# A change to a kernel

A Trainium2 kernel in raw Bass. Each change is traced through the code before it is run; then its result is given, and at the end why.

## The inputs

From the reference program:

~~~python
D_MODEL = 1024
BATCH = 1
SEQ = 256
DEPTH = 2
HEAD_DIM = 64
GROUP_HEADS = 4
GROUP_WIDTH = GROUP_HEADS * HEAD_DIM
N_GROUPS = 4
MIX_WIDTH = N_GROUPS * GROUP_WIDTH
ROPE_THETA = 10000.0
EPS = 1e-6
Q_BLOCK = 128
NEG = -1e30
MLA_Q_RANK = 192
MLA_KV_RANK = 128
MLA_NOPE = 64
MLA_ROPE = 32
MLA_V = 64
MLA_QK = MLA_NOPE + MLA_ROPE
SWA_KV_HEADS = 2
WINDOW = 128
MOBA_BLOCK = 256
MOBA_TOPK = 3
D_FF = 2816
CONV_WIDTH = 3
PLE_DIM = 256
SB_COLS = 3 * GROUP_WIDTH
MLA_COLS = MLA_Q_RANK + MLA_KV_RANK + MLA_ROPE
SWA_COLS = GROUP_WIDTH + 2 * SWA_KV_HEADS * HEAD_DIM
MOBA_COLS = 3 * GROUP_WIDTH
OFF_SB = 0
OFF_MLA = OFF_SB + SB_COLS
OFF_SWA = OFF_MLA + MLA_COLS
OFF_MOBA = OFF_SWA + SWA_COLS
N_IN = OFF_MOBA + MOBA_COLS
kernel_name = 'hybrid_parallel_head_groups_block'
_drawn_inputs = setup_inputs
def setup_inputs(seed: int = 0) -> dict:
    key = jax.random.key(seed)
    ks = jax.random.split(key, 32)
    f32 = jnp.float32
    def nrm(k, shape, fan_in):
        return jax.random.normal(k, shape, f32) * (fan_in ** -0.5)
    def gain(k, shape):
        return 1.0 + 0.05 * jax.random.normal(k, shape, f32)
    L = DEPTH
    return {
        'x': jax.random.normal(ks[0], (BATCH, SEQ, D_MODEL), f32),
        'p': jax.random.normal(ks[1], (DEPTH, BATCH, SEQ, PLE_DIM), f32),
        'positions': jnp.tile(jnp.arange(SEQ, dtype=jnp.int32)[None, :], (BATCH, 1)),
        'attn_norm': gain(ks[2], (L, D_MODEL)),
        'w_in': nrm(ks[3], (L, D_MODEL, N_IN), D_MODEL),
        'mla_q_norm': gain(ks[4], (L, MLA_Q_RANK)),
        'mla_w_uq': nrm(ks[5], (L, MLA_Q_RANK, GROUP_HEADS * MLA_QK), MLA_Q_RANK),
        'mla_kv_norm': gain(ks[6], (L, MLA_KV_RANK)),
        'mla_w_ukv': nrm(ks[7], (L, MLA_KV_RANK, GROUP_HEADS * (MLA_NOPE + MLA_V)), MLA_KV_RANK),
        'mla_q_gain': gain(ks[8], (L, MLA_QK)),
        'mla_k_gain': gain(ks[9], (L, MLA_QK)),
        'swa_q_gain': gain(ks[10], (L, HEAD_DIM)),
        'swa_k_gain': gain(ks[11], (L, HEAD_DIM)),
        'swa_sinks': 0.5 * jax.random.normal(ks[12], (L, GROUP_HEADS), f32),
        'moba_q_gain': gain(ks[13], (L, HEAD_DIM)),
        'moba_k_gain': gain(ks[14], (L, HEAD_DIM)),
        'group_norm': gain(ks[15], (L, MIX_WIDTH)),
        'w_o': nrm(ks[16], (L, MIX_WIDTH, D_MODEL), MIX_WIDTH * 2 * DEPTH),
        'ffn_norm': gain(ks[17], (L, D_MODEL)),
        'w_up': nrm(ks[18], (L, D_MODEL, 2 * D_FF), D_MODEL),
        'conv_w': nrm(ks[19], (L, CONV_WIDTH, 2 * D_FF), CONV_WIDTH),
        'conv_b': 0.01 * jax.random.normal(ks[20], (L, 2 * D_FF), f32),
        'w_down': nrm(ks[21], (L, D_FF, D_MODEL), D_FF * 2 * DEPTH),
        'ple_proj': nrm(ks[22], (L, PLE_DIM, D_MODEL), PLE_DIM * 2 * DEPTH),
        'ple_gate': nrm(ks[23], (L, D_MODEL, D_MODEL), D_MODEL),
    }
def setup_inputs(seed=0):
    import zlib
    import numpy as np
    out = dict(_drawn_inputs(seed))
    spreads = {}
    factors = {'mla_q_norm': 4.667,
     'mla_q_gain': 4.278,
     'mla_k_gain': 4.526,
     'swa_q_gain': 4.066,
     'swa_k_gain': 4.485,
     'swa_sinks': 64.0,
     'moba_q_gain': 4.8,
     'moba_k_gain': 4.567,
     'conv_b': 8.0}
    for name, (base, spread) in spreads.items():
        noise = np.random.default_rng([zlib.crc32(name.encode()), seed]).standard_normal(out[name].shape)
        drawn = base * np.exp(spread * noise) if base else spread * noise
        out[name] = __import__('jax').numpy.asarray(drawn.astype(out[name].dtype))
    for name, factor in factors.items():
        out[name] = (out[name] * factor).astype(out[name].dtype)
    return out
~~~

## The kernel

This version passes the check below. Parts that the changes do not touch are left out, as marked.

~~~python
from contextlib import ExitStack
import numpy as np
import concourse.bass as bass
from concourse import mybir
F32 = mybir.dt.float32
F32R = mybir.dt.float32r
BF16 = mybir.dt.bfloat16
I32 = mybir.dt.int32
ALU = mybir.AluOpType
ACT = mybir.ActivationFunctionType
AX = mybir.AxisListType
P = 128
D = 1024
SEQ = 256
DEPTH = 2
TT = SEQ // P
KT = D // P
H = 4
HD = 64
GW = H * HD
# ... lines 21 to 29 left out
OFF_SB, OFF_MLA = 0, 3 * GW
OFF_SWA = OFF_MLA + QR + KVR + PE_DIM
# ... lines 32 to 38 stand in the diff
S_KVN = S_QN + QR
S_SINK = S_KVN + KVR
S_ALL = S_SINK + H
RING = 3
# ... lines 43 to 49 left out
WO_ROWS = [(0, 2), (2, 2), (6, 1), (7, 1), (4, 2)]
# ... lines 51 to 79 left out
ST_X = _cols(8)
ST_L = _cols(8)
# ... lines 82 to 90 left out
RDEN = _cols(8)
ST_G = _cols(16)
# ... lines 93 to 100 stand in the diff
    "scores_ready": 9, "softmax_bias": 9, "sink_arg": 3,
    "sink_exp": 1, "probs_ready": 24, "probs_T": 9, "pt_ready": 9, "pv_ready": 4,
    "group_out": 4, "group_sq": 8, "group_done": 4, "sb_z": 3, "sb_abs": 3, "sb_exp": 3,
    "sb_log": 3, "sb_soft": 3, "sb_minus": 3, "sb_probs": 3, "groups_T": 4, "mix_ready": 4, "mix_low": 4,
    "wo_done": 3, "x_mid": 4, "tap2": 4 * STEPS, "tap1": 4 * STEPS, "conv_done": 4 * STEPS,
# ... lines 106 to 112 stand in the diff
EVEN_ODD = ((slice(0, HD), slice(0, H, 2)), (slice(HD, P), slice(1, H, 2)))
LOW_HIGH = ((slice(0, HD), slice(0, 2)), (slice(HD, P), slice(2, H)))
# ... lines 115 to 117 left out
AT_START, AT_MIDDLE, AT_GATE = (4, 5, 6, 7), (4, 6, 5, 7), (4, 5, 6, 7)
PROJ_BANKS = (4, 6, 5, 7)
def part_heads(order, part):
    if part == 1:
# ... lines 122 to 128 stand in the diff
            return ctx.enter_context(nc.sbuf_tensor(name, shape, dt))
        def sem(name):
            return ctx.enter_context(nc.semaphore(name))
# ... lines 132 to 136 left out
        hn = sb("hn", [P, TT, D])
        hT = sb("hT", [P, KT, SEQ])
        hT_h = sb("hT_h", [P, KT, SEQ], F32R)
        hT_l = sb("hT_l", [P, KT, SEQ], F32R)
# ... lines 141 to 147 stand in the diff
        p_sb = sb("p_sb", [P, TT, PLE])
        conv = sb("conv", [P, 4, 2 * FT])
        ident = sb("ident", [P, P])
# ... lines 151 to 154 left out
        neg_ones = sb("neg_ones", [P, P])
# ... lines 156 to 164 left out
        pr = sb("pr", [P, 2, TT, 512])
# ... lines 166 to 168 left out
        tmp = sb("tmp", [P, 1024])
# ... lines 170 to 172 left out
        qk_sb = sb("qk_sb", [P, H + 2, SEQ])
        v_moba = sb("v_moba", [P, TT, GW])
        v_swa = sb("v_swa", [P, TT, 2 * HD])
        v_sb = sb("v_sb", [P, TT, GW])
# ... lines 177 to 181 left out
        ps = ctx.enter_context(nc.psum_tensor("ps", [P, 8, 512], F32))
# ... lines 183 to 195 left out
        raw_landed = [sem(f"raw_landed{n}") for n in range(DEEP)]
        h_made = sem("h_made")
        l_made = sem("l_made")
        ffn_l_made = sem("ffn_l_made")
# ... lines 200 to 205 stand in the diff
        rope_done = sem("rope_done")
        dve_step, pool_step = sem("dve_step"), sem("pool_step")
        F = {name: sem(name) for name in PER_LAYER}
        block = ctx.enter_context(nc.Block())
        def load_small(eng, layer):
            eng.dma_start(sg[:], small_gains[layer].partition_broadcast(P)
                          ).then_inc(F["sg_landed"], 16)
            eng.dma_start(uq[:, 0, :], w_uq[layer][0:P, :]).then_inc(F["uq_landed"], 16)
            eng.dma_start(uq[0:QR - P, 1, :], w_uq[layer][P:QR, :]
                          ).then_inc(F["uq2_landed"], 16)
            eng.dma_start(ukv[:], w_ukv[layer]).then_inc(F["ukv_landed"], 16)
            eng.dma_start(conv_raw[:], conv_rows[layer]).then_inc(F["conv_landed"], 16)
        def before(layer):
            return {name: layer * count for name, count in PER_LAYER.items()}
# ... lines 220 to 222 left out
        def stat(a, n=1):
            return st[:, a:a + n]
        def per_head(ap, width):
            return ap.unsqueeze(2).broadcast_to([P, ap.shape[1], width])
        def unit_done(eng, layer, u, turn=0):
            eng.wait_ge(w_used, turn * 6 + (layer * UNITS + u + 1 + RING))
# ... lines 229 to 235 left out
        @block.sync
# ... lines 237 to 244 stand in the diff
                    slot, k = u % DEEP, src.shape[1]
                    if layer or u >= DEEP:
                        sp.wait_ge(w_used, turn * 6 + (layer * UNITS + u - DEEP + 1 + RING))
                    sp.dma_start(raw[:, slot, 0:COLS[u]].rearrange("p (k n) -> p k n", k=k),
                                 src).then_inc(raw_landed[slot], 16)
                def rows(w, k, n):
# ... lines 251 to 254 left out
                def load_down(s, u, turn=0):
                    load(w_down[layer][bass.ds(s * 256, 256), :].rearrange(
# ... lines 257 to 263 stand in the diff
                load(rows(ple_proj, 0, 2), U_PROJ)
# ... lines 265 to 287 left out
        def _(pool):
# ... lines 289 to 314 left out
            for layer in range(DEPTH):
# ... lines 316 to 353 left out
                def make_tables():
                    for i, c in enumerate((S_SWAQ, S_SWAK, S_MOBAQ, S_MOBAK)):
                        def gain(a, n):
                            return sg[:, a:a + n].unsqueeze(1).broadcast_to([P, TT, n])
                        for o, table, g in (
# ... lines 359 to 361 left out
                            last = pool.tensor_tensor(o, table, g, ALU.mult)
                    last.then_inc(F["tables"], 1)
                pool.wait_ge(F["sums_ready"], base["sums_ready"] + 1)
                mean(ST_L, 2, QR)
                chained(mean(ST_L + 2, 2, KVR))
                inverse_root(ST_L, 4).then_inc(F["roots"], 1)
# ... lines 368 to 371 left out
                pool.wait_ge(F["sums_ready"], base["sums_ready"] + 2)
# ... lines 373 to 380 left out
                for n in range(4):
# ... lines 382 to 388 stand in the diff
                    for u in range(U_LOOP, U_LOOP + 6):
# ... lines 390 to 395 left out
        @block.scalar
# ... lines 397 to 402 stand in the diff
                                      accum_out=stat(ST_X + i))
            for i in range(4):
                act.wait_ge(x_landed[i // 2], 16)
                x_square(i).then_inc(F["x_squared"], 1)
            for layer in range(DEPTH):
                base = before(layer)
                def high(u, turn=0):
# ... lines 410 to 412 left out
                    last = u - RING
                    while last in WHOLE:
                        last -= RING
                    act.wait_ge(w_used, turn * 6 + (layer * UNITS + last + 1 + RING))
                    act.activation(wh[:, u % RING, 0:n], raw[:, slot, 0:n], ACT.Copy
                                   ).then_inc(h_made, 1)
# ... lines 419 to 436 stand in the diff
                    else:
                        act.wait_ge(F["pv_ready"], base["pv_ready"] + 1)
                    for part in parts:
                        act.wait_ge(F["softmax_bias"], base["softmax_bias"] + PARTS * g + part + 1)
# ... lines 441 to 459 left out
                def group_mix(n):
                    g = GROUP_ORDER[n]
# ... lines 462 to 514 stand in the diff
                    copied(pr[:, 0, t, :], ps[:, 5 + 2 * t, :], "lat_T", 2, "mla_up_ready")
                act.wait_ge(F["mla_up_ready"], base["mla_up_ready"] + 4)
                act.wait_ge(F["sums_ready"], base["sums_ready"] + 1)
                act.activation(rot[:, :, 0:H * QK], mq.rearrange("p t h n -> p t (h n)"),
                               ACT.Square).then_inc(F["squared"], 1)
                act.wait_ge(F["conv_T"], base["conv_T"] + 1)
                for t in range(TT):
                    act.activation(
# ... lines 523 to 529 stand in the diff
                    c = slice(b * 512, (b + 1) * 512)
# ... lines 531 to 537 left out
                for b in range(3):
                    c = slice(b * 512, (b + 1) * 512)
                    act.wait_ge(F["sb_exp"], base["sb_exp"] + b + 1)
# ... lines 541 to 547 stand in the diff
                high(8)
# ... lines 549 to 555 left out
                for b in range(3):
                    c = slice(b * 512, (b + 1) * 512)
                    act.wait_ge(F["sb_minus"], base["sb_minus"] + b + 1)
# ... lines 559 to 572 stand in the diff
                exps(0, RS_MLA, DENS[0])
                group_mix(0)
                for t in range(TT):
# ... lines 576 to 579 left out
                    copied(qk_moba[:, H:H + 2, t * P:(t + 1) * P],
                           ps[:, t, 256:512].rearrange("p (k n) -> p k n", k=2),
# ... lines 582 to 588 stand in the diff
                for t in range(TT):
                    for rows, heads in LOW_HIGH:
                        copied(qk_swa[rows, heads, t * P:(t + 1) * P],
# ... lines 592 to 601 left out
                act.activation(stat(SNK, 8), stat(SNK, 8), ACT.Exp).then_inc(F["sink_exp"], 1)
# ... lines 603 to 666 left out
        def _(pe):
            pe.sem_inc(w_used, RING)
            pe.wait_ge(consts_made, 12)
            for layer in range(DEPTH):
                base = before(layer)
                def unit(u, turn=0):
# ... lines 673 to 680 left out
                def split_product(dst, a_h, a_l, b_h, b_l, start, stop):
                    pe.matmul(dst, a_h, b_h, start=start, stop=False, skip_group_check=True)
                    pe.matmul(dst, a_h, b_l, start=False, stop=False, skip_group_check=True)
                    return pe.matmul(dst, a_l, b_h, start=False, stop=stop,
                                     skip_group_check=True)
# ... lines 686 to 693 stand in the diff
                        if u in WHOLE:
                            mm = pe.matmul(o, hT[:, k, tok], raw[:, slot, c], start=k == 0,
                                           stop=k == KT - 1, skip_group_check=True)
                        else:
                            mm = split_product(o, hT_h[:, k, tok], hT_l[:, k, tok],
                                               wh[:, high, c], wl[:, slot, c], k == 0,
                                               k == KT - 1)
                    if t == TT - 1 and i == n - 1:
                        mm.then_inc(w_used, 1)
# ... lines 703 to 714 left out
                def x_T(src, banks, ready, free=None, quarters=range(4)):
                    for k in quarters:
# ... lines 717 to 723 stand in the diff
                                              src[:, t, c:c + P], ident[:])
                        mm.then_inc(F["xT_ready"], 1)
                def wide(u, n, k0, act_h, act_l, first, last, name=None, turn=0):
# ... lines 727 to 739 left out
                def scores(g, q, k, prev_mask, order=PAIRED):
                    def tile_0(heads):
                        for h in heads:
                            o = ps[:, 4, h * P:(h + 1) * P]
                            pe.matmul(o, q(h)[:, 0:P], k(h)[:, 0:P], start=(h == 0), stop=False,
                                      skip_group_check=True)
# ... lines 746 to 771 left out
                def pv(g, v, bank, order=PAIRED):
                    for part in range(PARTS):
                        pe.wait_ge(F["pt_ready"], base["pt_ready"] + PARTS * g + part + 1)
# ... lines 775 to 780 left out
                        for i, h in enumerate(order[part:part + 2]):
                            for k in range(TT):
                                c = PART_COLS[part].start + i * 256 + k * P
                                mm = pe.matmul(ps[:, bank, 256 + h * HD:256 + (h + 1) * HD],
# ... lines 785 to 796 stand in the diff
                project_T(M_SB_Q, 2)
                for a in range(4):
# ... lines 799 to 804 stand in the diff
                        mm = pe.transpose(ps[:, 6, k * 256 + t * P:k * 256 + (t + 1) * P],
                                          p_sb[:, t, k * P:(k + 1) * P], ident[:])
# ... lines 807 to 814 left out
                if layer == 0:
                    pe.wait_ge(consts_made, 16)
                pe.wait_ge(F["uq_landed"], base["uq_landed"] + 16)
                pe.wait_ge(F["uq2_landed"], base["uq2_landed"] + 16)
                pe.wait_ge(F["ukv_landed"], base["ukv_landed"] + 16)
                pe.wait_ge(F["cT_ready"], base["cT_ready"] + 2)
                pe.wait_ge(F["conv_ready"], base["conv_ready"] + 1)
# ... lines 822 to 865 left out
                for b in range(2):
                    for j in range(2):
# ... lines 868 to 872 left out
                        mm = pe.matmul(o[:, P:256], neg_ones[:],
                                       sb_sp[:, 1024 + h * P:1024 + (h + 1) * P], start=False,
                                       stop=True, skip_group_check=True)
                    mm.then_inc(F["sb_minus"], 1)
                pe.matmul(ps[:, 6, :], neg_tri[:], sb_sp[:, 1024:1536], start=False, stop=True,
# ... lines 878 to 884 stand in the diff
                        o = ps[:, 7, t * 256 + h * HD:t * 256 + (h + 1) * HD]
# ... lines 886 to 902 left out
                def project_out(n, banks=range(4)):
# ... lines 904 to 907 left out
                    for b in banks:
# ... lines 909 to 912 left out
                        if last and b == 0:
# ... lines 914 to 919 left out
                            for k, c in enumerate(cols):
                                mm = pe.matmul(ps[:, b, :], act_l[:, k0 % 2 + k, tok], wh[:, high, c],
                                               start=False, stop=k == m - 1,
                                               skip_group_check=True)
# ... lines 924 to 936 left out
                for t in range(TT):
                    for j in range(4):
# ... lines 939 to 945 stand in the diff
                project_tile(M_MOBA_V, 1, (2, 3), 0, part=range(0, 4))
# ... lines 947 to 952 left out
                pe.wait_ge(F["v_ready"], base["v_ready"] + 6)
# ... lines 954 to 991 left out
                pe.wait_ge(F["mix_ready"], base["mix_ready"] + 4)
# ... lines 993 to 999 stand in the diff
                        if half == 0:
                            if not (isinstance(s, int) and s < 1):
                                pe.wait_ge(F["conv_done"], base["conv_done"] + (s - 1) * 4)
                        for j in range(2):
# ... lines 1004 to 1006 left out
                            if first and half == 0 and j == 0:
                                pe.wait_ge(F["xT_low"], base["xT_low"] + 5)
                                for k, c in enumerate(cols):
                                    if k % 4 == 0:
                                        pe.wait_ge(F["xT_high"], base["xT_high"] + 7 + k // 4)
# ... lines 1012 to 1015 left out
                                for k, c in enumerate(cols):
                                    if k % 4 == 0:
                                        pe.wait_ge(F["xT_low"], base["xT_low"] + 7 + k // 4)
# ... lines 1019 to 1087 left out
        def _(dve):
# ... lines 1089 to 1118 left out
            def rope_tables():
# ... lines 1120 to 1122 left out
                for a in range(2):
                    dve.tensor_copy(rope_c32[:, :, a * 16:(a + 1) * 16], rope_c[:, :, 0:32:2])
                    last = dve.tensor_copy(rope_s32[:, :, a * 16:(a + 1) * 16],
# ... lines 1126 to 1138 stand in the diff
                    for k in quarters:
# ... lines 1140 to 1147 stand in the diff
                        return ap[:, :, c:c + n * HD].rearrange("p t (h n) -> p t h n", h=n)
                    src, r, o = view(pr[:, 1]), view(rot), view(tmp2)
                    last = tt(r, src, gc[:, i].unsqueeze(2).broadcast_to([P, TT, n, HD]), ALU.mult)
                    for a in range(2):
                        last = tt(o[:, :, :, a * w:(a + 1) * w],
# ... lines 1153 to 1156 left out
                def rotated(kh, name):
                    if kh == H:
                        tt(rot[:], rot[:], tmp2, ALU.add).then_inc(F[name], 1)
# ... lines 1160 to 1228 left out
                def divided(n, bank, den, pv_n):
                    dve.wait_ge(F["pv_ready"], base["pv_ready"] + pv_n)
                    chained(dve.reciprocal(stat(RDEN, 8), stat(den, 8)))
                    tt(out_heads(n), ps[:, bank, :].rearrange("p (t h n) -> p t h n", t=TT, h=H),
                       stat(RDEN, 8).rearrange("p (t h) -> p t h", t=TT).unsqueeze(3)
                       .broadcast_to([P, TT, H, HD]), ALU.mult).then_inc(F["group_out"], 1)
                def group_norm(n):
                    dve.wait_ge(F["roots"], base["roots"] + 7 + n)
                    c = GROUP_ORDER[n] * GW
                    for t in range(TT):
                        last = stt(hn[:, t, c:c + GW], hn[:, t, c:c + GW],
                                   stat(ST_G + 4 * n + 2 + t),
# ... lines 1241 to 1258 stand in the diff
                dve.wait_ge(F["squared"], base["squared"] + 2)
                for a, c, w in ((ST_L, 0, QR), (ST_L + 2, QR, KVR), (ST_PE, QR + KVR, PE_DIM)):
                    last = dve.tensor_reduce(stat(a, 2), rot[:, :, c:c + w], AX.X, ALU.add)
                sums_made(last, 1)
                def rope32(o, src, scratch, shape):
# ... lines 1264 to 1270 left out
                    for a in range(2):
                        last = tt(two[(*at, slice(a * 16, a * 16 + 16))],
# ... lines 1273 to 1283 left out
                dve.wait_ge(F["roots"], base["roots"] + 3)
                for t in range(TT):
                    for j, (c, w, g) in enumerate(((0, QR, S_QN), (QR, KVR, S_KVN))):
                        v = pr[:, 0, t, c:c + w]
                        last = stt(v, v, stat(ST_L + 4 + 2 * j + t), sg[:, g:g + w], ALU.mult,
# ... lines 1289 to 1297 stand in the diff
                                  rot[:, :, 0:H * QK].rearrange("p t (h n) -> p t h n", n=QK),
# ... lines 1299 to 1309 left out
                dve.wait_ge(F["roots"], base["roots"] + 4)
# ... lines 1311 to 1370 left out
                def add_to_x(name, unit, done):
                    for b in range(4):
# ... lines 1373 to 1375 left out
                        else:
# ... lines 1377 to 1383 stand in the diff
                    bank = 4 + 2 * par
                    for tap, name, before in ((1, "tap1", "tap2"), (0, "conv_done", "tap1")):
                        d = 2 - tap
                        for i in range(4):
# ... lines 1388 to 1390 left out
                            dve.wait_ge(F[before], base[before] + s * 4 + (2 * half + 2 if tap else i + 1))
                            stt(o, ps[:, bank + half, j * 256:j * 256 + SEQ - d],
                                conv[:, tap, f], o, ALU.mult, ALU.add).then_inc(F[name], 1)
# ... lines 1394 to 1396 left out
                    tt(g, g, cv[par][:, 2:4, :], ALU.mult).then_inc(F["prod"], 1)
# ... lines 1398 to 1407 left out
                for b in range(4):
                    t, c = quarter(b)
                    dve.wait_ge(F["sigmoid"], base["sigmoid"] + b + 1)
                    tt(hn[:, t, c], pp[b], hn[:, t, c], ALU.mult
# ... lines 1412 to 1421 stand in the diff
    import concourse.bacc as bacc
# ... lines 1423 to 1428 stand in the diff
    taps = a["conv_w"].reshape(DEPTH, 3, 2 * FT, P).transpose(0, 2, 1, 3)
# ... lines 1430 to 1436 stand in the diff
    nc = bacc.Bacc("TRN2", target_bir_lowering=False, num_devices=1,
# ... lines 1438 to 1444 left out
~~~

## The check

Each version is built for the chip and then run in the instruction-level simulator with its race detector on. The run must end, and the outputs must be finite and agree with the reference within bounds. A version can fail by a data race, a semaphore race, a deadlock, NaN or inf, wrong values, a read of memory that it has not written, or a refusal by the build. The simulator fills memory that was never written with NaN and refuses most reads of bytes that still belong to an earlier tile.

## Change 1, to the kernel above

~~~diff
--- before.py
+++ after.py
@@ -32,7 +32,7 @@
 OFF_MOBA = OFF_SWA + GW + 2 * 2 * HD
 MLA_COLS = QR + KVR + PE_DIM
 SB, MLA, SWA, MOBA = range(4)
-G_ATTN, G_FFN, G_GROUP = 0, D, 2 * D
+G_FFN, G_GROUP = 0, D
 S_SWAQ, S_SWAK, S_MOBAQ, S_MOBAK = 0, 64, 128, 192
 S_MLAQ, S_MLAK = 256, 256 + QK
 S_QN = S_MLAK + QK
@@ -93,8 +93,8 @@
 ST_ALL = _at[0]
 GROUP_ORDER = [SB, MLA, MOBA, SWA]
 PER_LAYER = {
-    "x_squared": 8, "roots": 12, "hn_ready": 8, "xT_ready": 12, "hT_act": 2, "hT_dve": 2,
-    "xT_high": 12, "xT_low": 12, "pr_ready": 7, "squared": 7, "sums_ready": 4, "ssk_ready": 1,
+    "x_squared": 8, "roots": 12, "hn_ready": 4, "xT_ready": 12, "hT_ready": 4, "diag_made": 1, "row_root": 1,
+    "xT_high": 12, "xT_low": 12, "pr_ready": 8, "squared": 7, "sums_ready": 4, "ssk_ready": 1,
     "lat_done": 2, "lat_T": 2, "cT_ready": 2, "mla_up": 2, "mla_up_ready": 4, "v_ready": 6,
     "mla_qk": 2, "mla_T": 2, "mT_ready": 4, "conv_T": 1, "conv_ready": 1, "moba_qk": 1,
     "moba_T": 2, "mobaT_ready": 6, "swa_qk": 1, "swa_T": 2, "swaT_ready": 6, "sbT_ready": 3,
@@ -106,7 +106,7 @@
     "silu": STEPS, "prod": STEPS, "g_high": STEPS, "g_low": STEPS, "p_T": 1, "pT_ready": 1,
     "proj_done": 3, "pp_ready": 4, "down_done": 3, "x_mlp": 4, "gate_ready": 3, "sigmoid": 4, "ple_term": 4,
     "x_done": 4, "tables": 1, "sg_landed": 16, "uq_landed": 16, "uq2_landed": 16,
-    "ukv_landed": 16, "conv_landed": 16, "p_landed": 16, "ng_landed": 16, "gain_landed": 16,
+    "ukv_landed": 16, "conv_landed": 16, "p_landed": 16, "ng_landed": 16,
 }
 PAIRED = (0, 2, 1, 3)
 GROUPED = (0, 1, 2, 3)
@@ -122,7 +122,7 @@
         return slice(0, H)
     heads = order[part:part + 2]
     return slice(H + heads[0], H + heads[1] + 1, heads[1] - heads[0])
-def build(nc, x_in, p_in, positions, w_in, w_uq, w_ukv, norm_gains, small_gains, w_o, w_up,
+def build(nc, x_in, p_in, positions, w_in, w_uq, w_ukv, attn_cols, norm_gains, small_gains, w_o, w_up,
           conv_rows, w_down, ple_proj, ple_gate, out):
     with ExitStack() as ctx:
         def sb(name, shape, dt=F32):
@@ -141,7 +141,9 @@
         gT_h = sb("gT_h", [P, 2, 2, SEQ], F32R)
         gT_l = sb("gT_l", [P, 2, 2, SEQ], F32R)
         pT = sb("pT", [P, 2, SEQ])
-        ng = sb("ng", [P, 3 * D])
+        ng = sb("ng", [P, 2 * D])
+        gcol = sb("gcol", [P, DEPTH, KT])
+        rrow = sb("rrow", [P, SEQ])
         sg = sb("sg", [P, S_ALL])
         uq = sb("uq", [P, 2, H * QK])
         ukv = sb("ukv", [P, H * 2 * HD])
@@ -200,6 +202,7 @@
         w_used = sem("w_used")
         x_landed = [sem(f"x_landed{t}") for t in range(TT)]
         pos_landed = sem("pos_landed")
+        gcol_landed = sem("gcol_landed")
         out_landed = sem("out_landed")
         consts_made = sem("consts_made")
         rope_step, rope_arg, rope_sin = sem("rope_step"), sem("rope_arg"), sem("rope_sin")
@@ -237,8 +240,6 @@
         def _(sp):
             for t in range(TT):
                 sp.dma_start(x[:, t, :], x_in[0, t * P:(t + 1) * P, :]).then_inc(x_landed[t], 16)
-            sp.dma_start(ng[:, 0:D], norm_gains[0, 0:D].partition_broadcast(P)
-                         ).then_inc(F["gain_landed"], 16)
             for layer in range(DEPTH):
                 base = before(layer)
                 def load(src, u, turn=0):
@@ -257,7 +258,7 @@
                         "(k p) n -> p k n", p=P), u, turn)
                 for u, (c, w, k, n) in enumerate(WIN_PARTS):
                     load(rows(w_in, k, n)[:, :, c:c + w], u)
-                    if layer == 0 and u == M_MLA_B:
+                    if layer == 0 and u == M_SB_Q:
                         load_small(sp, 0)
                 for n, (k, m) in enumerate(WO_ROWS):
                     load(rows(w_o, k, m), U_WO + n)
@@ -382,7 +383,7 @@
                     group_root(n)
                 for t in range(TT):
                     x_root(1, t)
-                pool.wait_ge(F["hn_ready"], base["hn_ready"] + 8)
+                pool.wait_ge(F["hn_ready"], base["hn_ready"] + 4)
                 for u in range(U_POOL, U_LOOP):
                     low(u)
                 with pool.Fori(0, LOOPS) as turn:
@@ -397,6 +398,7 @@
         def _(act):
             act.dma_start(pos_i[:], positions.rearrange("a (t p) -> p (a t)", p=P),
                           allow_slow_non_contiguous=True).then_inc(pos_landed, 16)
+            act.dma_start(gcol[:], attn_cols).then_inc(gcol_landed, 16)
             def x_square(i):
                 t, c = quarter(i)
                 return act.activation(hn[:, t, c], x[:, t, c], ACT.Square,
@@ -419,18 +421,28 @@
                 def x_high(n, banks, quarters=range(4)):
                     for k in quarters:
                         t, half = divmod(k, 2)
-                        act.wait_ge(F["xT_ready"], base["xT_ready"] + n + k + 1)
-                        if n == 0 and t == 1:
-                            act.wait_ge(F["hT_dve"], base["hT_dve"] + half + 1)
-                        act.activation(hT_h[:, 4 * half:4 * half + 4, t * P:(t + 1) * P],
-                                       ps[:, banks[k], :].rearrange("p (k n) -> p k n", k=4),
-                                       ACT.Copy).then_inc(F["xT_high"], 1)
+                        c = slice(4 * half, 4 * half + 4), slice(t * P, (t + 1) * P)
+                        if n == 0:
+                            act.wait_ge(F["hT_ready"], base["hT_ready"] + k + 1)
+                            src = hT[:, c[0], c[1]]
+                        else:
+                            act.wait_ge(F["xT_ready"], base["xT_ready"] + n + k + 1)
+                            src = ps[:, banks[k], :].rearrange("p (k n) -> p k n", k=4)
+                        act.activation(hT_h[:, c[0], c[1]], src, ACT.Copy
+                                       ).then_inc(F["xT_high"], 1)
                 def copied(dst, src, ready, n, done, **kw):
                     if ready == "unit":
                         unit_done(act, layer, n)
                     else:
                         act.wait_ge(F[ready], base[ready] + n)
                     act.activation(dst, src, ACT.Copy, **kw).then_inc(F[done], 1)
+                def rooted(dst, src, t, name, n, done):
+                    if name == "unit":
+                        unit_done(act, layer, n)
+                    else:
+                        act.wait_ge(F[name], base[name] + n)
+                    act.activation(dst, src, ACT.Identity, scale=stat(ST_X + 6 + t)
+                                   ).then_inc(F[done], 1)
                 def exps(g, rs, den, order=PAIRED, parts=range(PARTS)):
                     if g:
                         act.wait_ge(F["probs_T"], base["probs_T"] + PARTS * g)
@@ -462,53 +474,36 @@
                     copied(mixed(True, g),
                            ps[:, 7, :].rearrange("p (k n) -> p k n", k=2),
                            "groups_T", n + 1, "mix_ready")
-                for half in range(2):
-                    act.wait_ge(F["xT_ready"], base["xT_ready"] + half + 1)
-                    act.activation(hT[:, 4 * half:4 * half + 4, 0:P],
-                                   ps[:, AT_START[half], :].rearrange("p (k n) -> p k n", k=4),
-                                   ACT.Copy).then_inc(F["hT_act"], 1)
                 if layer:
                     act.wait_ge(F["x_done"], 4 * layer)
                     x_square(3).then_inc(F["x_squared"], 1)
-                x_high(0, AT_START, (0, 1))
+                x_high(0, AT_START)
                 if layer == 0:
                     act.wait_ge(rope_arg, 1)
                     for table, a in ((rope_s[:, :, 32:64], 0), (rope_c[:, :, 0:32], 64)):
                         act.activation(table, tmp[:, a:a + 64].rearrange("p (t n) -> p t n", t=TT),
                                        ACT.Sin).then_inc(rope_sin, 1)
-                x_high(0, AT_START, (2, 3))
                 high(2)
                 act.dma_start(p_sb[:], p_in[layer, 0].rearrange("(t p) n -> p t n", p=P)
                               ).then_inc(F["p_landed"], 16)
-                for t in range(TT):
-                    copied(pr[:, 0, t, 0:MLA_COLS], ps[:, t, 0:MLA_COLS], "unit", M_MLA_B,
+                act.wait_ge(F["roots"], base["roots"] + 2)
+                for t in range(TT):
+                    rooted(pr[:, 0, t, 0:MLA_COLS], ps[:, t, 0:MLA_COLS], t, "unit", M_MLA_B,
                            "pr_ready")
                 for t in range(TT):
                     act.wait_ge(F["pr_ready"], base["pr_ready"] + t + 1)
                     act.activation(rot[:, t, 0:MLA_COLS], pr[:, 0, t, 0:MLA_COLS], ACT.Square
                                    ).then_inc(F["squared"], 1)
                 high(3)
-                if layer == 0:
-                    act.wait_ge(consts_made, 16)
-                for rows, heads in EVEN_ODD:
-                    copied(qk_sb[rows, heads, :],
-                           ps[rows, 2, :].rearrange("p (k n) -> p k n", k=2),
-                           "unit", M_SB_Q, "sbT_ready", scale=HD ** -0.5)
                 copied(pT[:], ps[:, 6, :].rearrange("p (k n) -> p k n", k=2), "p_T", 1, "pT_ready")
                 high(4)
                 for t in range(TT):
                     copied(cT[:, :, t * P:(t + 1) * P],
                            ps[:, 4 + t, 0:384].rearrange("p (k n) -> p k n", k=3),
                            "lat_T", 1 + t, "cT_ready")
-                copied(qk_sb[:, H:H + 2, :], ps[:, 3, :].rearrange("p (k n) -> p k n", k=2),
-                       "unit", M_SB_K, "sbT_ready")
                 high(5)
-                act.dma_start(ng[:, D:3 * D], norm_gains[layer, D:3 * D].partition_broadcast(P)
+                act.dma_start(ng[:], norm_gains[layer, D:3 * D].partition_broadcast(P)
                               ).then_inc(F["ng_landed"], 16)
-                if layer + 1 < DEPTH:
-                    act.wait_ge(F["hn_ready"], base["hn_ready"] + 4)
-                    act.dma_start(ng[:, 0:D], norm_gains[layer + 1, 0:D].partition_broadcast(P)
-                                  ).then_inc(F["gain_landed"], 16)
                 for t in range(TT):
                     copied(mq[:, t].rearrange("p h n -> p (h n)"), ps[:, 4 + 2 * t, 0:H * QK],
                            "mla_up", 1 + t, "mla_up_ready")
@@ -523,7 +518,7 @@
                         tmp[:, t * 256:(t + 1) * 256].rearrange("p (h n) -> p h n", h=H),
                         mkv[:, t, :, 0:NOPE], ACT.Square).then_inc(F["squared"], 1)
                 for t in range(TT):
-                    copied(v_sb[:, t, :], ps[:, t, 0:256], "unit", M_SB_V, "v_ready")
+                    rooted(v_sb[:, t, :], ps[:, t, 0:256], t, "unit", M_SB_V, "v_ready")
                 high(6)
                 high(7)
                 for b in range(3):
@@ -541,7 +536,7 @@
                     act.activation(sb_e[:, c], sb_e[:, c], ACT.Ln, bias=1.0
                                    ).then_inc(F["sb_log"], 1)
                 for t in range(TT):
-                    copied(pr[:, 1, t, :], ps[:, 2 + t, :], "unit", M_MOBA_K, "pr_ready")
+                    rooted(pr[:, 1, t, :], ps[:, 2 + t, :], t, "unit", M_MOBA_K, "pr_ready")
                 act.wait_ge(F["pr_ready"], base["pr_ready"] + 4)
                 act.wait_ge(F["sums_ready"], base["sums_ready"] + 2)
                 act.activation(rot[:], pr[:, 1], ACT.Square).then_inc(F["squared"], 1)
@@ -559,14 +554,15 @@
                     act.activation(sb_e[:, c], ps[:, 4 + b, :], ACT.Exp
                                    ).then_inc(F["sb_probs"], 1)
                 act.wait_ge(F["moba_qk"], base["moba_qk"] + 1)
-                copied(pr[:, 1, :, 0:256], ps[:, 7, :].rearrange("p (t n) -> p t n", t=TT),
-                       "unit", M_SWA_Q, "pr_ready")
-                for t in range(TT):
-                    copied(pr[:, 1, t, 256:384], ps[:, 2 + t, 256:384], "unit", M_SWA_KV,
+                for t in range(TT):
+                    rooted(pr[:, 1, t, 0:256], ps[:, 7, t * 256:(t + 1) * 256], t, "unit",
+                           M_SWA_Q, "pr_ready")
+                for t in range(TT):
+                    rooted(pr[:, 1, t, 256:384], ps[:, 2 + t, 256:384], t, "unit", M_SWA_KV,
                            "pr_ready")
-                    act.activation(v_swa[:, t, :], ps[:, 2 + t, 384:512], ACT.Copy
-                                   ).then_inc(F["v_ready"], 1)
-                act.wait_ge(F["pr_ready"], base["pr_ready"] + 7)
+                    act.activation(v_swa[:, t, :], ps[:, 2 + t, 384:512], ACT.Identity,
+                                   scale=stat(ST_X + 6 + t)).then_inc(F["v_ready"], 1)
+                act.wait_ge(F["pr_ready"], base["pr_ready"] + 8)
                 act.activation(tmp2[:, :, 0:384], pr[:, 1, :, 0:384], ACT.Square
                                ).then_inc(F["squared"], 1)
                 group_squares(0)
@@ -582,7 +578,7 @@
                            "moba_T", 1 + t, "mobaT_ready")
                 high(11)
                 for t in range(TT):
-                    copied(v_moba[:, t, :], ps[:, 2 + t, 0:256], "unit", M_MOBA_V, "v_ready")
+                    rooted(v_moba[:, t, :], ps[:, 2 + t, 0:256], t, "unit", M_MOBA_V, "v_ready")
                 high(12)
                 group_squares(1)
                 exps(1, RS_MOBA, DENS[1], parts=(0, 1))
@@ -686,8 +682,7 @@
                 def project_tile(u, t, banks, col, quarters=None, part=None):
                     (slot, high), (_, w, k0, n) = unit(u), WIN_PARTS[u]
                     if quarters is not None:
-                        name = ("hT_act", "hT_dve")[t]
-                        pe.wait_ge(F[name], base[name] + quarters + 1)
+                        pe.wait_ge(F["hT_ready"], base["hT_ready"] + 2 * t + quarters + 1)
                     for i in part or range(n):
                         k, c, tok = k0 + i, slice(i * w, (i + 1) * w), slice(t * P, (t + 1) * P)
                         o = ps[:, banks[t], col:col + w]
@@ -717,7 +712,12 @@
                         t, half = divmod(k, 2)
                         if free and half == 0:
                             pe.wait_ge(F[free], base[free] + 2 * t + 2)
-                        pe.wait_ge(F[ready[0]], base[ready[0]] + ready[1] + k + 1)
+                        if ready:
+                            pe.wait_ge(F[ready[0]], base[ready[0]] + ready[1] + k + 1)
+                        elif layer:
+                            pe.wait_ge(F["x_done"], 4 * (layer - 1) + k + 1)
+                        else:
+                            pe.wait_ge(x_landed[t], 16)
                         for j in range(4):
                             c = (4 * half + j) * P
                             mm = pe.transpose(ps[:, banks[k], j * P:(j + 1) * P],
@@ -785,12 +785,19 @@
                                                pt[:, c:c + P], v(h, k), start=(k == 0),
                                                stop=(k == TT - 1), skip_group_check=True)
                     mm.then_inc(F["pv_ready"], 1)
-                x_T(hn, AT_START, ("hn_ready", 0), quarters=(0, 1))
-                project_tile(M_MLA_A, 0, (0, 1), 0, quarters=0)
-                project_tile(M_MLA_B, 0, (0, 1), 0, quarters=1, part=(0, 1))
-                x_T(hn, AT_START, ("hn_ready", 0), quarters=(2, 3))
-                project_tile(M_MLA_B, 0, (0, 1), 0, part=(2, 3))
-                project_tile(M_MLA_A, 1, (0, 1), 0, quarters=0)
+                if layer == 0:
+                    x_T(x, AT_START, None)
+                    project_tile(M_MLA_A, 0, (0, 1), 0, quarters=0)
+                    project_tile(M_MLA_A, 1, (0, 1), 0, quarters=0)
+                    project_tile(M_MLA_B, 0, (0, 1), 0, quarters=1)
+                else:
+                    x_T(x, AT_START, None, quarters=(0, 1))
+                    project_tile(M_MLA_A, 0, (0, 1), 0, quarters=0)
+                    x_T(x, AT_START, None, quarters=(2,))
+                    project_tile(M_MLA_B, 0, (0, 1), 0, quarters=1, part=(0, 1))
+                    x_T(x, AT_START, None, quarters=(3,))
+                    project_tile(M_MLA_B, 0, (0, 1), 0, part=(2, 3))
+                    project_tile(M_MLA_A, 1, (0, 1), 0, quarters=0)
                 project_tile(M_MLA_B, 1, (0, 1), 0, quarters=1)
                 pe.wait_ge(F["conv_landed"], base["conv_landed"] + 16)
                 pe.wait_ge(F["xT_low"], base["xT_low"] + 4)
@@ -799,6 +806,9 @@
                     mm = pe.transpose(ps[:, 7, a * 44:a * 44 + 44], conv_raw[:, a, :],
                                       ident[0:2 * FT, 0:2 * FT])
                 mm.then_inc(F["conv_T"], 1)
+                pe.wait_ge(F["diag_made"], base["diag_made"] + 1)
+                pe.matmul(ps[:, 7, 256:512], neg_ones[:], tmp[:, 768:1024], start=True,
+                          stop=True, skip_group_check=True).then_inc(F["row_root"], 1)
                 pe.wait_ge(F["p_landed"], base["p_landed"] + 16)
                 for k in range(2):
                     for t in range(TT):
@@ -878,7 +888,7 @@
                           skip_group_check=True).then_inc(F["sb_minus"], 1)
                 pe.wait_ge(F["pr_ready"], base["pr_ready"] + 4)
                 project(M_SWA_KV, (2, 3), 256)
-                pe.wait_ge(F["pr_ready"], base["pr_ready"] + 5)
+                pe.wait_ge(F["pr_ready"], base["pr_ready"] + 6)
                 pe.wait_ge(F["sb_probs"], base["sb_probs"] + 3)
                 for t in range(TT):
                     for h in range(H):
@@ -939,7 +949,7 @@
                         mm = pe.transpose(ps[:, t, j * P:(j + 1) * P], rot[:, t, j * P:(j + 1) * P],
                                           ident[:])
                     mm.then_inc(F["moba_T"], 1)
-                pe.wait_ge(F["pr_ready"], base["pr_ready"] + 7)
+                pe.wait_ge(F["pr_ready"], base["pr_ready"] + 8)
                 pe.wait_ge(F["v_ready"], base["v_ready"] + 4)
                 project_tile(M_MOBA_V, 0, (2, 3), 0)
                 group_T(0)
@@ -993,7 +1003,7 @@
                 project_out(4)
                 project_p(2)
                 project_p(3)
-                x_T(hn, AT_MIDDLE, ("hn_ready", 4), free="pp_ready")
+                x_T(hn, AT_MIDDLE, ("hn_ready", 0), free="pp_ready")
                 def up(s, par, u, turn=0, first=False):
                     for half in range(2):
                         slot, high = unit(u + half, turn)
@@ -1126,13 +1136,22 @@
                                            rope_s[:, :, a * 32:(a + 1) * 32:2])
                 last.then_inc(rope_done, 1)
                 dve.wait_ge(rope_done, 1)
+            def turned(layer, k):
+                base = before(layer)
+                t, half = divmod(k, 2)
+                dve.wait_ge(F["xT_ready"], base["xT_ready"] + k + 1)
+                c = slice(4 * half, 4 * half + 4)
+                tt(hT[:, c, t * P:(t + 1) * P],
+                   ps[:, AT_START[k], :].rearrange("p (k n) -> p k n", k=4),
+                   gcol[:, layer, c].unsqueeze(2).broadcast_to([P, 4, P]), ALU.mult
+                   ).then_inc(F["hT_ready"], 1)
             for layer in range(DEPTH):
                 base = before(layer)
-                def norm(n, quarters, base):
-                    for i in quarters:
+                def norm(n):
+                    for i in range(4):
                         t, c = quarter(i)
                         dve.wait_ge(F["roots"], base["roots"] + 10 * n + t + 1)
-                        g = ng[:, n * D + c.start:n * D + c.stop]
+                        g = ng[:, G_FFN + c.start:G_FFN + c.stop]
                         stt(hn[:, t, c], x[:, t, c], stat(ST_X + 6 + t), g, ALU.mult, ALU.mult
                             ).then_inc(F["hn_ready"], 1)
                 def x_low(n, banks, quarters=range(4)):
@@ -1140,8 +1159,10 @@
                         t, half = divmod(k, 2)
                         o = (slice(None), slice(4 * half, 4 * half + 4), slice(t * P, (t + 1) * P))
                         dve.wait_ge(F["xT_high"], base["xT_high"] + n + k + 1)
-                        tt(hT_l[o], ps[:, banks[k], :].rearrange("p (k n) -> p k n", k=4),
-                           hT_h[o].bitcast(F32), ALU.subtract).then_inc(F["xT_low"], 1)
+                        src = hT[o] if n == 0 else ps[:, banks[k], :].rearrange(
+                            "p (k n) -> p k n", k=4)
+                        tt(hT_l[o], src, hT_h[o].bitcast(F32), ALU.subtract
+                           ).then_inc(F["xT_low"], 1)
                 def rotate(i, c, n):
                     w = HD // 2
                     def view(ap):
@@ -1241,18 +1262,20 @@
                                    ng[:, G_GROUP + c:G_GROUP + c + GW], ALU.mult, ALU.mult)
                     last.then_inc(F["group_done"], 1)
                 if layer == 0:
-                    dve.wait_ge(F["gain_landed"], 16)
-                    norm(0, range(4), base)
-                x_low(0, AT_START, (0, 1))
-                if layer == 0:
+                    dve.wait_ge(gcol_landed, 16)
+                    for k in range(4):
+                        turned(layer, k)
                     rope_angles()
-                for half in range(2):
-                    dve.wait_ge(F["xT_ready"], base["xT_ready"] + 2 + half + 1)
-                    dve.tensor_copy(hT[:, 4 * half:4 * half + 4, P:SEQ],
-                                    ps[:, AT_START[2 + half], :].rearrange("p (k n) -> p k n", k=4)
-                                    ).then_inc(F["hT_dve"], 1)
-                x_low(0, AT_START, (2, 3))
+                else:
+                    for k in range(2, 4):
+                        turned(layer, k)
+                x_low(0, AT_START)
                 low(2)
+                dve.wait_ge(F["roots"], base["roots"] + 2)
+                for t in range(TT):
+                    last = ts(tmp[:, 768 + t * P:768 + (t + 1) * P], ident[:],
+                              stat(ST_X + 6 + t), -1.0, ALU.mult, ALU.mult)
+                last.then_inc(F["diag_made"], 1)
                 if layer == 0:
                     rope_tables()
                 dve.wait_ge(F["sg_landed"], base["sg_landed"] + 16)
@@ -1289,9 +1312,23 @@
                                    ALU.mult)
                     last.then_inc(F["lat_done"], 1)
                 dve.wait_ge(F["conv_T"], base["conv_T"] + 1)
+                dve.wait_ge(F["row_root"], base["row_root"] + 1)
+                dve.tensor_copy(rrow[:], ps[:, 7, 256:512])
                 dve.tensor_copy(conv[:], ps[:, 7, 0:176].rearrange("p (a n) -> p a n", a=4)
                                 ).then_inc(F["conv_ready"], 1)
+                def sb_rooted(rows, heads, bank, scale):
+                    c = ps[rows, bank, :].rearrange("p (k n) -> p k n", k=2)
+                    stt(qk_sb[rows, heads, :], c, scale,
+                        rrow[rows].unsqueeze(1).broadcast_to([rows.stop - rows.start, 2, SEQ]),
+                        ALU.mult, ALU.mult).then_inc(F["sbT_ready"], 1)
                 low(4)
+                if layer == 0:
+                    dve.wait_ge(consts_made, 16)
+                unit_done(dve, layer, M_SB_Q)
+                for rows, heads in EVEN_ODD:
+                    sb_rooted(rows, heads, 2, HD ** -0.5)
+                unit_done(dve, layer, M_SB_K)
+                sb_rooted(slice(0, P), slice(H, H + 2), 3, 1.0)
                 low(5)
                 dve.wait_ge(F["squared"], base["squared"] + 5)
                 dve.tensor_reduce(stat(ST_M, 8),
@@ -1377,7 +1414,7 @@
                             unit_done(dve, layer, unit)
                         tt(x[:, t, c], x[:, t, c], ps[:, b, :], ALU.add).then_inc(F[done], 1)
                 add_to_x("wo_done", U_PROJ - 1, "x_mid")
-                norm(1, range(4), base)
+                norm(1)
                 x_low(4, AT_MIDDLE)
                 low(U_FFN + 1)
                 def mlp(s, par):
@@ -1412,10 +1449,9 @@
                        ).then_inc(F["ple_term"], 1)
                     dve.wait_ge(F["ple_term"], base["ple_term"] + b + 1)
                     tt(x[:, t, c], x[:, t, c], hn[:, t, c], ALU.add).then_inc(F["x_done"], 1)
-                    if layer + 1 < DEPTH and b > 1:
-                        if b == 2:
-                            dve.wait_ge(F["gain_landed"], 16 * (layer + 2))
-                        norm(0, ((0, 1), (2, 3))[b - 2], before(layer + 1))
+                    if layer + 1 < DEPTH and b == 2:
+                        turned(layer + 1, 0)
+                        turned(layer + 1, 1)
 def kernel(x, p, positions, attn_norm, w_in, mla_q_norm, mla_w_uq, mla_kv_norm, mla_w_ukv,
            mla_q_gain, mla_k_gain, swa_q_gain, swa_k_gain, swa_sinks, moba_q_gain, moba_k_gain,
            group_norm, w_o, ffn_norm, w_up, conv_w, conv_b, w_down, ple_proj, ple_gate):
@@ -1423,6 +1459,7 @@
     from concourse.bass_utils import run_bass_kernel_spmd
     a = {k: np.asarray(v) for k, v in locals().items() if k not in ("bacc", "run_bass_kernel_spmd")}
     norm_gains = np.concatenate([a["attn_norm"], a["ffn_norm"], a["group_norm"]], axis=1)
+    attn_cols = a["attn_norm"].reshape(DEPTH, KT, P).transpose(2, 0, 1)
     small = np.concatenate([a[n] for n in (
         "swa_q_gain", "swa_k_gain", "moba_q_gain", "moba_k_gain", "mla_q_gain", "mla_k_gain",
         "mla_q_norm", "mla_kv_norm", "swa_sinks")], axis=1)
@@ -1430,7 +1467,7 @@
     bias = a["conv_b"].reshape(DEPTH, 2 * FT, 1, P)
     conv_rows = np.concatenate([taps, bias], axis=2)
     arrays = {"x_in": a["x"], "p_in": a["p"], "positions": a["positions"], "w_in": a["w_in"],
-              "w_uq": a["mla_w_uq"], "w_ukv": a["mla_w_ukv"], "norm_gains": norm_gains,
+              "w_uq": a["mla_w_uq"], "w_ukv": a["mla_w_ukv"], "attn_cols": attn_cols, "norm_gains": norm_gains,
               "small_gains": small, "w_o": a["w_o"], "w_up": a["w_up"], "conv_rows": conv_rows,
               "w_down": a["w_down"], "ple_proj": a["ple_proj"], "ple_gate": a["ple_gate"]}
     arrays = {k: np.ascontiguousarray(v) for k, v in arrays.items()}
~~~

### Trace

1. Hunks in order.
- Constants: `G_ATTN` goes, `G_FFN, G_GROUP = 0, D`.
- `PER_LAYER`: `hn_ready` 8→4, `hT_ready` 4, `diag_made` 1, `row_root` 1, `pr_ready` 7→8; `gain_landed`, `hT_act` and `hT_dve` go.
- Buffers: `ng` shrinks to `2 * D`; `gcol` [P,2,8] and `rrow` [P,256] appear; new semaphore `gcol_landed`.
- SP: the gain DMA goes; `load_small` moves to `M_SB_Q`.
- Pool: the `hn_ready` wait becomes +4.
- ACT: loads `gcol`; `x_high` reads `hT` for n=0; `rooted` scales PSUM copies; the `qk_sb` copies go; the `ng` DMA is whole.
- PE: waits on `hT_ready`; transposes `x` directly; adds a matmul of `tmp[:, 768:1024]` into `ps[:, 7, 256:512]`; `pr_ready` waits become +6 and +8.
- DVE: `turned` writes `hT`; the diagonal goes to `tmp`; `rrow` is copied; `sb_rooted` writes `qk_sb`; the end of the layer calls `turned(layer + 1, 0)` and `(…, 1)`.
- Host: `attn_cols`.

2. `ng` indices. `norm` reads `ng[:, 0:1024]`, and group norm reads `D + c` up to 2048. The DMA brings `norm_gains[layer, D:3 * D]`, 2048 columns. They fit. `attn_cols` is `reshape(2, 8, 128).transpose(2, 0, 1)`, hence [128,2,8], made contiguous, the same shape as `gcol`. The gain of feature k*128+p sits at partition p, column k, which matches the transposed `hT`. This closes.

3. Layer 0 start. PE waits `x_landed[t]` at 16 and transposes into banks 4, 5, 6, 7. `xT_ready` reaches 1..4; DVE waits k+1 and `gcol_landed` at 16, then `hT_ready` reaches 1..4. ACT waits `hT_ready` k+1, reads `hT` and raises `xT_high`. DVE waits `xT_high` k+1 before reading its own `hT[o]` in `x_low`, so DVE's write is ordered with DVE's read through ACT. PE tile waits are 2*t+quarters+1: 1, 3, 2, 4, matching the quarters written.

4. Could the layer boundary deadlock? With layer=1, PE waits `x_done` at 1, 2, 3, 4. DVE has issued the first three increments when b == 2, then waits `xT_ready` 13 and 14, which need only `x_done` 1 and 2. PE's quarter 2 needs 3, already on the way; quarter 3 needs 4, which DVE gives at b == 3. DVE then runs `turned` 2 and 3. No cycle. Banks 0 and 1 are next written after `hT_ready` 5, which follows the `sigmoid` wait of 3, so their gate results have been read.

5. Is old `hT` still being read at `turned(1, 0)`? PE's reads precede the new `xT_ready`, and matmuls complete in program order by the Trainium skill's TensorE page. ACT's reads precede `xT_high`, which DVE waited for. This closes.

6. `pr_ready` counts. MLA gives 2, MoBA K gives 4, SWA Q gives 6, and the KV keys give 8. Bank 7 is freed by the two Q copies, and PE waits 6. The mixed use of banks 2 and 3 ends with 8 and the `v_ready` wait of 4. `rooted` follows ACT's wait of `roots` +2. The counts agree.

7. Arithmetic of `rrow`. The diagonal holds `-r[p]` and the stationary operand is `neg_ones`, so each output row is the sum of (-1)(-r), namely r per token. `qk_sb` columns are tokens, so the scale is right. The matmul follows `diag_made`. It clears the written-bits of bank 7, but only finished transposes sit there.
PE uses `neg_ones` before its `consts_made` 16 wait. The lines that make it are left out, so that stays open: the path Pool → `roots` → DVE → `diag_made` may cover it.

8. Bank 7 reads. DVE waits `conv_T` and `row_root`, copies columns 256:512 to `rrow`, then copies the convolution columns with `conv_ready`. The MLA up-products wait for `conv_ready`. Vector instructions are strict FIFO, and the passing code signals groups through the last instruction only. The PSUM side closes.

9. Who orders the SBUF write of `rrow` with its read? The write is `dve.tensor_copy(rrow[:], ps[:, 7, 256:512])`, with no increment. The next DVE instruction raises `conv_ready`. The read is `rrow[rows].unsqueeze(1)` in `sb_rooted`, also on DVE. The Trainium skill's VectorE page says that the DRAIN does not make a same-engine read-after-write safe and that AWS's compiler treats one as needing a semaphore. It also says that one intervening op removed the stale read on silicon, so the physical hazard is small here. The check's race detector asks instead for an ordering edge.

10. Which waits stand between them? `low(4)` depends on the raw landing and ACT's high part; ACT issues `high(4)` after `pT_ready` and before the `cT` copies, and nothing printed there waits for `conv_ready`. `dve.wait_ge(consts_made, 16)` concerns Pool's constants. `unit_done(dve, layer, M_SB_Q)` waits for PE's `project_T(M_SB_Q, 2)`, which PE issues before the convolution transposes, hence before `row_root` and before `rrow` was written. None carries news of DVE's own copy. PE does wait `conv_ready`, but after that projection, and the first `sb_rooted` call needs no later PE product. The inside of `low` is left out; nothing printed suggests a self wait in it.

11. Does the passing code rely on DVE program order elsewhere? `rope_tables` ends with `last.then_inc(rope_done, 1)` and `dve.wait_ge(rope_done, 1)`. The final term waits `ple_term` b+1 just after raising it. The convolution tap 0 waits `tap1` at i+1, with the other taps' instructions between them. `chained(dve.reciprocal(...))` precedes its reader. Even distant producers on DVE get a wait, which fits a detector that needs an explicit edge whatever the distance. `rrow` has none. The same gap arises in layer 1.

12. Remaining places. `tmp[:, 768:1024]` lies clear of the uses 0:128 and 0:512 printed under the name `tmp`; other users are left out. `sb_rooted` uses partitions 0:64, 64:128 and 0:128 with one PSUM and one SBUF tensor input, both starting in the same partition, which is legal. `sbT_ready` totals 3 (two from `EVEN_ODD`, one for K), as before. `ST_X + 6 + t` is rewritten only after the mid-layer squares, which ACT issues after its last `rooted` read. These close, apart from the omitted lines.

13. Ranking: the first fault met is DVE's read of `rrow` with no semaphore edge from DVE's write, present on every schedule in layer 0. The `neg_ones` question is second and only possible. Values and counts look right. The forecast is a reported data race on `rrow`, with the residual doubt in `low` and in how the detector treats distant instructions of one engine.

Verdict before the run: it fails with a data race (chance of passing: 24 in 100).

### Result

The version failed with a data race.

~~~text
RaceCondition: Single-core race (core 0)
READ(rrow) without proper synchronization with prior op WRITE(rrow) which is DVE instruction #43, but this READ is only synchronized with DVE instructions through #37.
Prior Instruction I-5165 : DVE TensorCopy wait:S[row_root]>=1 out=[dt.float32@rrow_set:[[256, 128], [1, 256]]] in=[dt.float32@ps_set+3840:[[4096, 128], [1, 256]]] 
Current Instruction I-5171 : DVE TensorScalarPtr wait:S[w_used]>=6 out=[dt.float32@qk_sb_set:[[1536, 64], [512, 2], [1, 256]]] in=[dt.float32@ps_set+1024:[[4096, 64], [1, 512]], 0.125, dt.float32@rrow_set:[[256, 64], [0, 2], [1, 256]]] op0=AluOpType.mult reverse0=False op1=AluOpType.mult reverse1=False apply_transpose=False is_tensor_scalar_addr=False is_scalar_tensor_tensor=True is_tensor_tensor_scan=False negate_second_output=False  update:S[sbT_ready]++1
~~~

## Trying a fix

Steps 9 to 11 found this: the unsignalled `rrow` copy is DVE instruction #43, and the first `sb_rooted` read, I-5171, knows DVE only through #37. A self wait on `conv_ready`, raised by the copy's successor, supplies the edge for all three reads, in both layers.

~~~diff
--- before.py
+++ after.py
@@ -1325,4 +1325,5 @@
                 if layer == 0:
                     dve.wait_ge(consts_made, 16)
+                dve.wait_ge(F["conv_ready"], base["conv_ready"] + 1)
                 unit_done(dve, layer, M_SB_Q)
                 for rows, heads in EVEN_ODD:
~~~

`conv_ready` rises once a layer, on the Vector instruction right after the `rrow` copy, so the wait covers the copy, as other groups signalled by their last instruction are covered. No count changes, and the awaited increment is earlier in DVE's own order, so no cycle arises. The next increment follows the wait. What remains is a fault later than I-5171: reuse of banks 2 and 3 or of `tmp[:, 768:1024]` in omitted lines, or a wrong value. Chance of passing: 82 in 100.

The patched version passed the check.

The run confirms that the wait on `conv_ready` closes the reported pair and that no later fault shows in either layer; the patched version was not run on a chip. The patch cures the fault. It also orders the reads behind the `conv` copy, which already stands earlier in DVE's queue, and keeps the whole change. The `rrow` copy raises nothing itself; giving it a semaphore of its own, awaited before the first `sb_rooted` call, would be another place to mend.

## Why change 1 failed

The rule comes from the message: an earlier DVE write counts for a later DVE read only if a wait or an explicit drain carries its completion. The Trainium skill's VectorE page likewise says that the DRAIN does not make a same-engine read-after-write safe.

Before the change there was no row to wait for: ACT filled `qk_sb` from PSUM with at most a constant scale, and for the data that it read the wait for PE's product was enough.

For a chip, likely only the checker objects. The `conv` copy stands between write and read, and the page measured that one intervening DVE op removes the stale read in its cases. This pair was not run on hardware.

The trace in hindsight. Steps 9 and 10 decided it, and they hold. The recounts hold too: `xT_ready` 13 and 14, `pr_ready` 2, 4, 6, 8, `v_ready` 4, `sbT_ready` 3. Step 10 rested partly on the left-out body of `low`; the message settles that nothing there orders the pair. Step 7's doubt about `neg_ones` before `consts_made` 16 also stands in the patched version, which the simulator accepted; the lines making it are left out. The same holds for the unseen users of `tmp` in step 12.

To carry over. When the writer and the reader of an SBUF buffer stand in the same engine's queue, check that a wait before the read covers the write's own completion. A wait on another engine's product does so only if that product itself came after a wait for the write.
